# A change to a kernel

A Trainium2 kernel in raw Bass. Each change is traced through the code before it is run; then its result is given, and at the end why.

## The inputs

From the reference program:

~~~python
D_MODEL = 1024
BATCH = 1
SEQ = 256
DEPTH = 2
D_FF = 2816
N_EVEN = (DEPTH + 1) // 2
N_ODD = DEPTH // 2
N_ADA = 9
EPS = 1e-6
NEG_INF = -1e30
Q_BLOCK = 128
CONV_WIDTH = 512
CONV_GROUPS = 8
CONV_TAPS = 3
MLA_HEADS = 8
MLA_NOPE = 64
MLA_ROPE = 32
MLA_V = 64
Q_LORA = 256
KV_LORA = 128
ROPE_THETA = 10000.0
HY_IN = 3 * CONV_WIDTH + Q_LORA + KV_LORA + MLA_ROPE
HY_MIX = CONV_WIDTH + MLA_HEADS * MLA_V
NSA_HEADS = 16
NSA_KV_HEADS = 2
NSA_GROUP = NSA_HEADS // NSA_KV_HEADS
NSA_DK = 64
CMP_BLOCK = 32
CMP_STRIDE = 16
CMP_HID = 128
SLC_BLOCK = 64
N_SEL = 8
WINDOW = 512
FORCE_SCORE = 1e4
NSA_KV_W = 2 * NSA_KV_HEADS * NSA_DK
NSA_IN = NSA_HEADS * NSA_DK + 3 * NSA_KV_W + 3 * NSA_HEADS
N_MIXERS = 2
CONV_WIDTH_2 = 31
N_HEADS = 8
HEAD_DIM = 64
QK_WIDTH = N_HEADS * 2 * HEAD_DIM
V_WIDTH = N_HEADS * 2 * HEAD_DIM
RMS_EPS = 1e-6
SUBLN_EPS = 1e-5
LN_EPS = 1e-5
N_CONV_LAYERS = (DEPTH + 1) // 2
N_ATTN_LAYERS = DEPTH // 2
_drawn_inputs = setup_inputs
def setup_inputs(seed=0):
    out = dict(first_inputs(seed))
    for name, value in second_inputs(seed + 1).items():
        if name != "x":
            out[name + "_2"] = value
    return out
def setup_inputs(seed=0):
    import zlib
    import numpy as np
    out = dict(_drawn_inputs(seed))
    spreads = {}
    factors = {'norm_g': 3.615,
     'hy_q_norm': 8.0,
     'hy_kv_norm': 8.0,
     'nsa_cmp_pe': 21.264,
     'nsa_gate_b': 23.262,
     'attn_lambda_q1_2': 6.694,
     'attn_lambda_q2_2': 3.944,
     'conv_b_pw1_2': 2.667,
     'conv_ln_b_2': 2.809}
    for name, (base, spread) in spreads.items():
        noise = np.random.default_rng([zlib.crc32(name.encode()), seed]).standard_normal(out[name].shape)
        drawn = base * np.exp(spread * noise) if base else spread * noise
        out[name] = __import__('jax').numpy.asarray(drawn.astype(out[name].dtype))
    for name, factor in factors.items():
        out[name] = (out[name] * factor).astype(out[name].dtype)
    return out
~~~

## The kernel

This version passes the check below. Parts that the changes do not touch are left out, as marked.

~~~python
import math
from contextlib import ExitStack
from itertools import groupby
import numpy as np
import concourse.bass as bass
from concourse import mybir
F32 = mybir.dt.float32
F32R = mybir.dt.float32r
BF16 = mybir.dt.bfloat16
I32 = mybir.dt.int32
ALU = mybir.AluOpType
ACT = mybir.ActivationFunctionType
# ... lines 13 to 17 left out
KD = D // P
# ... lines 19 to 24 left out
NADA = 9
PAIR = 4
# ... lines 27 to 66 left out
    def take(self, name, n=1):
        v = self.get(name, 0)
        self[name] = v + n
        return v
def program(nc, x_in, pos_in, vec_in, con_in, ada_in, stream_in, out):
    ctx = ExitStack()
    with ctx:
# ... lines 74 to 83 left out
        ada_acc = sb("ada_acc", [P, PAIR * P])
# ... lines 85 to 99 left out
        cact = sb("cact", [P, 8])
        mod = sb("mod", [P, 2 * NADA * KD])
# ... lines 102 to 135 left out
        M = ps("M", [P, 512])
# ... lines 137 to 146 left out
        ada_mac = sem("ada_mac")
        ada_cols = sem("ada_cols")
# ... lines 149 to 152 left out
        ada_mod = sem("ada_mod")
# ... lines 154 to 156 left out
        sq_ready = sem("sq_ready")
# ... lines 158 to 229 left out
        def modv(layer, j, k=0, n=1):
            at = (layer * NADA + j) * KD + k
            return mod[:, at:at + n]
# ... lines 233 to 261 left out
        ADA_MIX = (14, 15)
# ... lines 263 to 265 left out
        def ada_chunks(buf):
            if buf < 2:
                w = ada_raw[:, buf, :].rearrange("p (k n) -> p k n", k=KD)
# ... lines 269 to 377 left out
        def _(sp):
# ... lines 379 to 384 left out
            def next_slab():
                j = c.take("slab")
                load(j % 3, j, j // 3)
# ... lines 388 to 396 left out
            def load_ada(buf, q, done):
                if done is not None:
                    sp.wait_ge(ada_mac, done)
                sp.dma_start(ada_raw[:, buf, :], ada_in[bass.ds(q, 1), :, :].rearrange("a p n -> (a p) n")
                             ).then_inc(ada_in_[buf], 16)
            def begin():
# ... lines 403 to 411 left out
                sp.wait_ge(ada_mac, KD)
# ... lines 413 to 445 left out
            def hybrid():
# ... lines 447 to 452 left out
                load_ada(0, ADA_MIX[0], KD * (ADA_MIX[0] - ADA_PE))
                some(HY_SLABS[3:9])
                load_ada(0, ADA_MIX[1], KD * (ADA_MIX[1] - ADA_PE))
# ... lines 456 to 468 left out
        def _(pe):
# ... lines 470 to 482 left out
            def begin():
                def acc_cols(q, n, acc):
                    pe.wait_ge(ada_mac, n * KD)
                    for j in range(PAIR):
                        mm = nc.tensor.matmul(first_bank(q)[:, j * WIDE:(j + 1) * WIDE], acc[:, j * P:(j + 1) * P],
                                              one[:, 0:1].to_broadcast([P, WIDE]), start=True, stop=True)
                    mm.then_inc(ada_first, 1)
                def matvec(q, buf):
                    w = ada_chunks(buf)
                    for j in range(PAIR):
                        for k in range(KD):
                            mm = nc.tensor.matmul(first_bank(q)[:, j * WIDE:(j + 1) * WIDE],
                                                  w[k][:, j * P:(j + 1) * P], cact[:, k:k + 1].to_broadcast([P, WIDE]),
# ... lines 496 to 500 left out
                keep_warm(10)
                pe.wait_ge(ada_in_[2], 32)
                matvec(1, 2)
                acc_cols(0, 1, ada_acc)
                tree_sums(hf)
                keep_warm(10)
                acc_cols(2, 2, gf)
                pe.wait_ge(ada_late[0], 16)
                w = ada_chunks(0)
                for j in range(PAIR):
                    for k in range(KD // 2):
                        nc.tensor.matmul(first_bank(3)[:, j * WIDE:(j + 1) * WIDE], w[k][:, j * P:(j + 1) * P],
                                         cact[:, k:k + 1].to_broadcast([P, WIDE]), start=(j == 0 and k == 0), stop=False,
                                         skip_group_check=True)
                spread()
                pe.wait_ge(ada_part, KD // 2)
                for j in range(PAIR):
                    mm = nc.tensor.matmul(first_bank(3)[:, j * WIDE:(j + 1) * WIDE], ada_acc[:, j * P:(j + 1) * P],
                                          one[:, 0:1].to_broadcast([P, WIDE]), start=False, stop=True,
                                          skip_group_check=True)
                mm.then_inc(ada_first, 1)
            def sums(parts, ones_):
                for i, (done, n, sq) in enumerate(parts):
                    pe.wait_ge(done, n)
                    for t in range(TT):
                        mm = nc.tensor.matmul(M[:, t * WIDE:(t + 1) * WIDE], sq[:, t * P:(t + 1) * P], ones_[:, 0:WIDE],
                                              start=(i == 0 and t == 0), stop=(i == len(parts) - 1),
                                              skip_group_check=True)
                mm.then_inc(stat_ready, 1)
            def spread(fill=None):
                if fill:
                    keep_warm(fill[0])
                pe.wait_ge(root_ready, TT * c.take("stat") + TT)
                for t in range(TT):
                    mm = nc.tensor.matmul(N[:, t * P:(t + 1) * P], root[:, t:t + 1].to_broadcast([P, P]),
                                          ident[:, :], start=True, stop=True)
                mm.then_inc(rstd_ready, 1)
                if fill:
                    keep_warm(fill[1])
            def stat(n_chunks, ones_, base=0):
                s0 = c.take("sq", n_chunks)
                sums([(sq_ready, s0 + k + 1, hf[:, base + k, :]) for k in range(n_chunks)], ones_)
                spread()
            def tree_sums(sq):
                s0, p0 = c.take("sq", KD), c.take("pair", 3)
                sums([(sq_ready, s0 + 5, sq[:, 4, :]), (sq_ready, s0 + 6, sq[:, 5, :]),
                      (pair_ready, p0 + 3, sq[:, 0, :]), (sq_ready, s0 + 7, sq[:, 6, :]),
                      (sq_ready, s0 + 8, sq[:, 7, :])], ones[1024])
            def stat_tree(sq):
                tree_sums(sq)
                spread(fill=(4, 5))
            def norm(n):
                if n in DEFERRED:
                    c.take("sq", KD)
# ... lines 555 to 560 stand in the diff
                pe.wait_ge(h_ready, c["h"] - KD + k + 1)
            def unit(slot):
                return [w[slot][:, :].rearrange("p (s k n) -> p k s n", s=2, k=KD // 2) for w in (hi, lo)]
            def mm3_tok(out_, k, t, w_hi, w_lo, start, stop):
                at = slice(t * P, (t + 1) * P)
                nc.tensor.matmul(out_, h_hi[:, k, at], w_hi, start=start, stop=False)
                nc.tensor.matmul(out_, h_hi[:, k, at], w_lo, start=False, stop=False)
                return nc.tensor.matmul(out_, h_lo[:, k, at], w_hi, start=False, stop=stop)
            def up(slot, part):
                w_hi, w_lo = unit(slot)
                for t in range(TT):
                    for kk in range(KD // 2):
                        k = part * KD // 2 + kk
                        mm = mm3_tok(ab_tok[:, t], k, t, w_hi[:, kk], w_lo[:, kk], k == 0, k == KD - 1)
                mm.then_inc(used[slot], 1)
            def first_up():
                c.take("half")
                js = [c.take("slab") for _ in range(2)]
                for part, j in enumerate(js):
                    pe.wait_ge(lo_done[j % 3], j // 3 + 1)
                    w_hi, w_lo = unit(j % 3)
                    for kk in range(KD // 2):
                        k = part * KD // 2 + kk
                        if k:
                            wait_h(k)
                            for t in range(TT):
                                mm = mm3_tok(y_tok[:, t], k, t, w_hi[:, kk], w_lo[:, kk], False, k == KD - 1)
                            continue
                        pe.wait_ge(hh_ready, c["h"] - KD + 1)
                        for t in range(TT):
                            for w in (w_hi, w_lo):
                                nc.tensor.matmul(y_tok[:, t], h_hi[:, 0, t * P:(t + 1) * P], w[:, 0], start=w is w_hi,
                                                 stop=False)
                        wait_h(0)
                        for t in range(TT):
                            nc.tensor.matmul(y_tok[:, t], h_lo[:, 0, t * P:(t + 1) * P], w_hi[:, 0], start=False,
                                             stop=False)
                    mm.then_inc(used[j % 3], 1)
            def turn_gated(done):
                pe.wait_ge(gf_done, done)
                for t in range(TT):
                    for cc in range(2):
                        mm = nc.tensor.transpose(N[:, cc * T + t * P:cc * T + (t + 1) * P],
                                                 gf[:, t * T + cc * P:t * T + (cc + 1) * P], ident[:, :])
                mm.then_inc(g_turned, 1)
            def by_chunk(banks):
                js = [c.take("slab") for _ in banks]
                half = c.take("half") + 1
                pe.wait_ge(hh_ready, c["h"] - KD + 1)
                for i, (j, bank) in enumerate(zip(js, banks)):
                    s_ = j % 3
                    pe.wait_ge(*((lo_half, half) if i else (lo_done[s_], j // 3 + 1)))
                    for cc in range(2):
                        for w in (hi[s_], lo[s_]):
# ... lines 615 to 822 left out
            def hybrid():
# ... lines 824 to 852 left out
                cols(ADA_MIX[0])
# ... lines 854 to 876 left out
                for i in range(4):
                    pe.wait_ge(read_act, q_act + i + 1)
                    pe.wait_ge(read_dve, q_dve + i + 1)
                    outs = halves(banks[i])
                    for cc in range(2):
                        at = (2 * i + cc) * P
                        mm = mm3(outs[cc], w_hi[:, at:at + P], w_lo[:, at:at + P], z_hi[:, 0:T], z_lo[:, 0:T],
                                 True, True)
                    mm.then_inc(res_ready if i < 3 else done, 1)
                    c.take("read_a")
                    keys_read["mla", i] = c["read_a"]
                pe.wait_ge(kr_ready, 2)
                pe.wait_ge(ada_mod, ADA_MIX[0] + 1)
                c.take("read_c", 3)
                def piece(reader, cc):
                    def run():
                        held["reader"] = reader
                        if cc == 0 and reader == "y":
                            pe.wait_ge(cu_done, 3)
                        half(cc)
                    return run
                def out_part(j, chunks):
                    if chunks[0] == 0:
                        held["out", j] = slab()
                    w_hi, w_lo, done = held["out", j]
                    for k in chunks:
                        if k == 0 or k == 2:
                            pe.wait_ge(yc_split, k // 2 + 1)
                        if k >= 4 and j == 0:
                            wait_h(k)
                        th, tl = (((g_hi, g_lo), (z_hi, z_lo))[k // 2] if k < 4 else (h_hi[:, k, :], h_lo[:, k, :]))
                        if k < 4:
                            th, tl = (a[:, k % 2 * T:(k % 2 + 1) * T] for a in (th, tl))
                        for cc in range(2):
                            at = k * 2 * P + cc * P
                            mm = mm3(Y[:, 2 * j + cc, :], w_hi[:, at:at + P], w_lo[:, at:at + P], th, tl,
                                     k == 0 and cc == 0, k == KD - 1, skip_group_check=True)
                    if chunks[-1] == KD - 1:
                        mm.then_inc(done, 1)
                attention(mla_groups(), LEAD["mla"], {
                    0: piece("c", 0), 1: piece("c", 1), 2: piece("y", 0), 3: piece("y", 1), 4: piece("y", 0),
                    5: piece("y", 1), 6: lambda: out_part(0, range(0, 4)), 7: lambda: out_part(1, range(0, 4))})
                pe.wait_ge(o_read, c["batch"])
                for m in range(2):
                    bank = result((h_ready, c["h"] + 2 * m + 2))
                    for cc in range(2):
                        for t in range(TT):
                            at = (2 * m + cc) * P
                            mm = nc.tensor.transpose(bank[:, cc * T + t * P:cc * T + (t + 1) * P],
                                                     ot[:, t, at:at + P], ident[:, :])
                    mm.then_inc(turned, 1)
                c.take("res")
                c["hist"].append(c["hist"][-2])
                c.take("h", 4)
# ... lines 931 to 938 stand in the diff
                def parts(w, outs, which):
                    w_hi, w_lo, done = w
                    for i in which:
                        cc, k = divmod(i, KD)
                        at = k * 2 * P + cc * P
                        mm = mm3(outs[cc], w_hi[:, at:at + P], w_lo[:, at:at + P], h_hi[:, k, :], h_lo[:, k, :],
                                 k == 0, k == KD - 1)
                        if i == 2 * KD - 1:
                            mm.then_inc(done, 1)
                def compressed(kv, between):
                    w_hi, w_lo, done = held["c"] if kv else slab()
                    pe.wait_ge(cmp_in, kv + 1)
                    out_ = (M, N)[kv][:, 0:2 * NCMP]
                    th, tl = ((g_hi, g_lo), (z_hi, z_lo))[kv]
                    for j in range(16):
                        mm = mm3(out_, w_hi[:, j * P:(j + 1) * P], w_lo[:, j * P:(j + 1) * P],
                                 th[:, j * 2 * NCMP:(j + 1) * 2 * NCMP], tl[:, j * 2 * NCMP:(j + 1) * 2 * NCMP],
                                 j == 0, j == 15)
                        if j == 15:
                            mm.then_inc(done, 1)
                        between(j)
                held = {}
                held["w"], held["outs"] = slab(), halves(result("a"))
                parts(held["w"], held["outs"], range(KD))
                def gate_part(k):
                    if k == 0:
                        held["g"] = slab()
                    w_hi, w_lo, done = held["g"]
                    at = k * 2 * P
                    mm = mm3(y_bank(2)[0:48, 0:T], w_hi[:, at:at + 48], w_lo[:, at:at + 48], h_hi[:, k, :], h_lo[:, k, :],
                             k == 0, k == KD - 1)
                    if k == KD - 1:
                        mm.then_inc(done, 1)
                compressed(0, lambda j: parts(held["w"], held["outs"], [KD + j]) if j < KD else gate_part(j - KD))
                held["w"], held["outs"] = slab(), halves(result("a"))
                keys_read["q", 0] = c["read_a"]
                parts(held["w"], held["outs"], range(6))
                pe.wait_ge(gate_copied, 1)
                for t in range(TT):
                    mm = nc.tensor.transpose(y_bank(3)[:, t * 48:(t + 1) * 48], gate_rows[:, t * P:(t + 1) * P],
                                             ident[0:48, 0:48])
                mm.then_inc(gate_turned, 1)
                held["c"] = slab()
                def token_part(i):
                    if i == 0:
                        held["v"], held["vouts"] = slab(), halves(result("d"))
                    w_hi, w_lo, done = held["v"]
                    t, k = divmod(i, KD)
                    mm = mm3(held["vouts"][t], h_hi[:, k, t * P:(t + 1) * P], h_lo[:, k, t * P:(t + 1) * P],
                             w_hi[:, k * 2 * P:(k + 1) * 2 * P], w_lo[:, k * 2 * P:(k + 1) * 2 * P],
                             k == 0, k == KD - 1)
                    if i == 2 * KD - 1:
                        mm.then_inc(done, 1)
                parts(held["w"], held["outs"], range(6, 12))
# ... lines 993 to 1159 left out
        def _(act):
# ... lines 1161 to 1170 left out
            def next_slab():
                if c.get("ahead", 0):
                    c["ahead"] -= 1
                else:
                    j = c.take("slab")
                    split(j % 3, j // 3)
# ... lines 1177 to 1181 left out
            def begin():
                act.wait_ge(vec_loaded, 16)
                nc.scalar.activation(cact[:, :], v("c", 0, 8), ACT.Silu).then_inc(act_ready, 1)
# ... lines 1185 to 1577 left out
                def evict(b_, b0):
                    pair, t = divmod(b_, 2)
                    if pair >= 2 and t == 0:
                        act.wait_ge(ot_ready, pair - 1)
                    at = pair * 2 * P
                    o = out_bank(b0 + b_)[:, 0:2 * P]
                    nc.scalar.activation(ot[:, t, at:at + 2 * P], o, ACT.Copy)
                    for h in range(2):
                        ins = nc.scalar.activation(hf[:, b_, h * P:(h + 1) * P], o[:, h * P:(h + 1) * P], ACT.Square,
                                                   accum_out=head_sq[:, pair % 2, 2 * t + h:2 * t + h + 1])
                    ins.then_inc(o_read, 1)
                beside = {4 * (pair - 1) + i: (lambda run=run, pair=pair: run(pair)) for pair in range(1, 4)
                          for i, run in ((0, queries), (2, keys), (3, values))}
                beside.update({12: lambda: turn_pair(0), 13: lambda: turn_pair(1), 15: sqrt_table})
                attention(diff_groups(), LEAD["diff"], beside, evict)
                act.wait_ge(head_var, 1)
                nc.scalar.activation(rec[:, 0:8], var[:, 0:8], ACT.Sqrt).then_inc(head_root, 1)
                next_slab()
                turn_pair(2)
                turn_pair(3)
                next_slab()
            steps = {"begin": begin, "norm": norm, "ffn": ffn, "add": add, "final": final, "hybrid": hybrid, "nsa": nsa,
                     "conformer": conformer, "diff": diff}
            for kind, *a in plan:
                if kind in steps:
                    steps[kind](*a)
        @block.vector
        def _(dve):
            c = Count()
            def link(ins):
                n = c.take("link") + 1
                ins.then_inc(dve_link, 1)
                dve.wait_ge(dve_link, n)
            def split(slot, n):
                dve.wait_ge(hi_done[slot], n + 1)
                nc.vector.tensor_tensor(lo[slot][:, :], raw[slot][:, :], hi[slot][:, :].bitcast(F32),
                                        ALU.subtract).then_inc(lo_done[slot], 1)
            def next_slab():
                if c.get("ahead", 0):
                    c["ahead"] -= 1
                else:
                    j = c.take("slab")
                    split(j % 3, j // 3)
            def ahead(n=2):
                n = min(n, NSLAB - c.get("slab", 0))
                for _ in range(n):
                    next_slab()
                c["ahead"] = n
            def low_part(j, part):
                slot, at = j % 3, slice(part * SLAB // 2, (part + 1) * SLAB // 2)
                dve.wait_ge(hi_done[slot], j // 3 + 1)
                nc.vector.tensor_tensor(lo[slot][:, at], raw[slot][:, at], hi[slot][:, at].bitcast(F32), ALU.subtract
                                        ).then_inc(lo_done[slot] if part else lo_half, 1)
# ... lines 1631 to 1641 stand in the diff
            def lanes(q):
                dve.wait_ge(ada_mac, q * KD + KD * (1 - ADA_PE))
                nc.vector.tensor_reduce(ada_lane[:, :], ada_acc[:, :].rearrange("p (b i) -> p b i", i=32), AXX, ALU.add,
                                        apply_transpose=True).then_inc(ada_laned, 1)
            def first_mod(q, n):
                dve.wait_ge(ada_first, n)
                nc.vector.tensor_tensor(mod[:, q * PAIR:(q + 1) * PAIR], first_bank(q)[:, 0:PAIR * WIDE:WIDE],
                                        v("ada_b", q * PAIR, PAIR), ALU.add).then_inc(ada_mod, 1)
            def mod_out(q):
                dve.wait_ge(ada_cols, q + (1 - ADA_BEGIN))
                at = q * PAIR
                for quad in range(4):
                    rows = slice(32 * quad, 32 * quad + 32)
                    ins = nc.vector.tensor_tensor(mod[rows, bass.ds(at, PAIR)], M[rows, quad:16:4],
                                                  vec[rows, bass.ds(at + VEC["ada_b"][0], PAIR)], ALU.add)
                ins.then_inc(ada_mod, 1)
            def begin():
                nc.vector.memset(one[:, :], 1.0)
                nc.vector.memset(eps_[:, :], EPS)
                nc.vector.memset(ln_eps[:, :], 1e-5)
                for n, t in ones.items():
                    nc.vector.memset(t[:, :], 1.0 / n)
                nc.vector.memset(pr[:, :, :], 0.0)
                nc.vector.memset(small[:, :], 0.0)
                nc.vector.memset(zero_b[:, :], 0.0).then_inc(const_ready, 1)
                dve.wait_ge(act_ready, 1)
                mac(0, ADA_PE, 0)
                dve.wait_ge(con_loaded, 16)
                con = hf[:, :, :].rearrange("p k t -> p (k t)")
                nc.vector.tensor_copy(ident[:, :], con[:, 0:P])
                for quad in range(4):
                    rows = slice(32 * quad, 32 * quad + 32)
                    nc.vector.tensor_copy(over_quads[rows, :].rearrange("p (b i) -> p b i", b=4),
                                          con[rows, 32 * quad:32 * quad + 32].unsqueeze(1).to_broadcast([32, 4, 32]))
                nc.vector.tensor_copy(ident_b[:, :], con[:, 0:P])
                nc.vector.tensor_copy(causal_b[:, :], con[:, CON["causal"]:CON["causal"] + P])
                nc.vector.tensor_copy(dist_b[:, :, :].rearrange("p a b -> p (a b)"),
                                      con[:, CON["dist"]:CON["dist"] + TT * T])
                nc.vector.tensor_copy(cmp_b[:, :, :].rearrange("p a b -> p (a b)"),
                                      con[:, CON["cmp"]:CON["cmp"] + TT * NCMP])
                for h in range(8):
                    nc.vector.tensor_scalar(slope_b[:, h, :], con[:, 0:P], -SLOPES[h], None, ALU.mult)
                nc.vector.tensor_copy(small[:, 0:4], con[:, CON["row_ok"]:CON["row_ok"] + 4]
                                      ).then_inc(const_ready, 1)
                mac(1, ADA_PE + 1, 0, gf)
                root_of_sqrt()
                first_mod(1, 1)
                first_mod(0, 2)
                first_mod(2, 3)
                next_slab()
                dve.wait_ge(ada_late[1], 16)
                w = ada_chunks(0)
                for k in range(KD // 2, KD):
                    if k == KD // 2:
                        ins = nc.vector.tensor_scalar(ada_acc[:, :], w[k], cact[:, k:k + 1], None, ALU.mult)
                    else:
                        dve.wait_ge(ada_part, k - KD // 2)
                        ins = nc.vector.scalar_tensor_tensor(ada_acc[:, :], w[k], cact[:, k:k + 1], ada_acc[:, :],
# ... lines 1700 to 1705 left out
                c["ada0"] = 1
# ... lines 1707 to 1790 left out
            def norm(n):
# ... lines 1792 to 1796 left out
                if n < 6:
                    l, j = divmod(n, 3)
                    dve.wait_ge(ada_mod, c["mod"])
# ... lines 1800 to 1804 left out
                if n >= 6:
                    second_half()
# ... lines 1807 to 1812 left out
                for k in range(KD + 1):
# ... lines 1814 to 1829 left out
                    if k == 3:
                        second_half()
# ... lines 1832 to 1845 left out
            def ffn(f):
                q0, n_ada = ADA_FFN.get(f, (0, 0))
                a0 = c.take("ada0", n_ada)
# ... lines 1849 to 1860 left out
                def step(i, b, out_, mac_, a, first=False):
# ... lines 1862 to 1868 left out
                    if out_:
                        mod_out(i + (q0 - 2))
                    if mac_:
                        mac(0, i + (q0 - 1), i + (a0 - 1))
# ... lines 1873 to 1882 left out
                if c["slab"] < NSLAB:
                    split(c["slab"] % 3, c["slab"] // 3)
                gate_lo(g0 + NSTEP - 1, z_hi, z_lo)
                if n_ada == NSTEP - 1:
                    c["last_mod"] = q0 + NSTEP - 2
                if n_ada:
                    c["mod"] = q0 + n_ada
            def add(n):
                c.take("x_new", KD)
                half = 0.5 if n % 3 != 1 else 1.0
                j0 = c["slab"]
                n_ahead = min(2, NSLAB - j0)
                yg0 = (n - 6) * KD - 2 * c.get("by_act", 0)
                def gates_():
                    if n < 6:
                        if c.get("last_mod"):
                            mod_out(c.pop("last_mod"))
                        dve.wait_ge(ada_mod, c["mod"])
                        g_src = modv(n // 3, 3 * (n % 3) + 2, 0, KD)
                    else:
                        l, j = divmod(n - 6, 3)
                        g_src = v("mix_post", l * KD, KD) if j == 1 else v("ffn_post", (2 * l + j // 2) * KD, KD)
                    ins = nc.vector.tensor_scalar(gate[:, :], g_src, half, None, ALU.mult)
                    if n >= 6 and n % 3 != 1:
                        ins.then_inc(gate_set, 1)
                        dve.wait_ge(gate_set, c.take("gate_set") + 1)
                    else:
                        link(ins)
                    if n == 7:
                        link(nc.vector.tensor_tensor(gate_bias[:, :], gate[:, :], v("b_pw2", 0, KD), ALU.mult))
                def first_low():
                    if n_ahead:
                        split(j0 % 3, j0 // 3)
                def second_low():
                    if n_ahead:
                        low_part(j0 + 1, 0)
                        c["half_of"] = j0 + 1
                def out_of(b):
                    if n < 6:
                        result_bank(dve, c, n, b)
                    else:
                        dve.wait_ge(sq_ready, SQ_DONE["add", n] - KD + 2 * b + 2)
                    for k in (2 * b, 2 * b + 1):
                        if n < 6:
                            nc.vector.scalar_tensor_tensor(x[:, k, :], Y[:, k, :], gate[:, k:k + 1], x[:, k, :],
                                                           ALU.mult, ALU.add).then_inc(x_new, 1)
                        else:
                            nc.vector.tensor_scalar(hf[:, k, :], Y[:, k, :], gate[:, k:k + 1],
                                                    gate_bias[:, k:k + 1] if n == 7 else None, ALU.mult,
                                                    *([ALU.add] if n == 7 else [])).then_inc(yg_ready, 1)
                if n % 3 == 1:
                    gates_()
                    out_of(0)
                    first_low()
# ... lines 1937 to 1947 stand in the diff
                    out_of(1)
                    out_of(2)
                    if n < 6:
                        out_of(3)
                    second_low()
                c["slab"] += n_ahead
                c["ahead"] = n_ahead
                if n < 6:
                    return
                root_of_sqrt()
                dve.wait_ge(rstd_ready, c["stat"] - c.get("unspread", 0))
                by_act = n % 3 != 1
                if by_act:
                    c.take("by_act")
                for k in range(KD + 2):
                    if k < KD:
                        if by_act and k >= KD - 2:
                            dve.wait_ge(yg_last, 2 * c["by_act"])
                        else:
                            dve.wait_ge(yg_ready, yg0 + k + 1)
                        nc.vector.tensor_tensor(hf[:, k, :], hf[:, k, :], N[:, 0:T], ALU.mult).then_inc(dve_link, 1)
                        c.take("link")
                    if k == 0 or 2 <= k <= KD:
                        j = max(k - 1, 0)
                        dve.wait_ge(dve_link, c["link"] - (1 if 0 < k < KD else 0))
                        nc.vector.tensor_tensor(x[:, j, :], x[:, j, :], hf[:, j, :], ALU.add).then_inc(x_new, 1)
                    if n + 1 in DEFERRED and k >= 2:
                        low_half(n + 1, k - 2)
                    if n + 1 in DEFERRED and k == 4:
                        second_half()
            def final():
                c.take("x_new", KD)
                root_of_sqrt()
                dve.wait_ge(rstd_ready, c["stat"] - c.get("unspread", 0))
                for k in range(KD + 1):
                    if k < KD:
                        nc.vector.scalar_tensor_tensor(x[:, k, :], x[:, k, :], v("final_g", k), N[:, 0:T],
                                                       ALU.mult, ALU.mult).then_inc(x_new, 1)
                    if k >= 1:
                        low_half(6, k - 1)
                    if k == 3:
                        second_half()
            def start_mixer():
                c["base"] = c["slab"] - c["ahead"]
            def ready(j):
                j += c["base"]
                dve.wait_ge(used[j % 3], j // 3 + 1)
            def passing(n=1):
                dve.wait_ge(res_ready, c.take("passing", n) + n)
            def bank():
                return AB[:, c.take("res") % 2, :]
            def halves(bank_):
                return [bank_[:, 0:T], bank_[:, T:2 * T]]
            def reciprocals(bt, n):
# ... lines 2002 to 2057 left out
            def hybrid():
# ... lines 2059 to 2064 left out
                mac(0, ADA_MIX[0], c.take("ada0"))
                lanes(ADA_MIX[0])
# ... lines 2067 to 2095 left out
                nc.vector.tensor_tensor(hf[64:96, 1, :], hf[64:96, 1, :], rstd[64:96, :], ALU.add).then_inc(kr_sum, 1)
                conv_banks = [y_bank(0), y_bank(1), N]
                def conv(n):
                    bk = conv_banks[n] if n < 3 else bank()
                    dve.wait_ge(u_copied, c.take("cu") + 1)
                    nc.vector.tensor_tensor(cu[:, n, 2:T + 2], silu[:, (n % 2) * T:(n % 2 + 1) * T], bk[:, T:2 * T],
                                            ALU.mult).then_inc(cu_done, 1)
                    dve.wait_ge(cu_done, c["cu"])
                    y = hf[:, 4 + n, :]
                    link(nc.vector.tensor_scalar(y, cu[:, n, 0:T], v("hy_conv", n), None, ALU.mult))
                    for tap in (1, 2):
                        link(nc.vector.scalar_tensor_tensor(y, cu[:, n, tap:tap + T], v("hy_conv", tap * 4 + n), y,
                                                            ALU.mult, ALU.add))
                conv(0)
                next_slab()
                dve.wait_ge(kr_sum, 1)
                for at in (64, 96):
                    nc.vector.tensor_copy(kT[at:at + 32, :, :], hf[64:96, 1, :].unsqueeze(1).to_broadcast([32, 8, T])
                                          ).then_inc(kr_ready, 1)
                mod_out(ADA_MIX[0])
                banks = [AB[:, 0, :], AB[:, 1, :], y_bank(2), y_bank(3)]
                for h in range(0, 8, 2):
                    passing() if h < 6 else ready(4)
                    nc.vector.tensor_tensor(qT[64:128, h:h + 2, :],
                                            banks[h // 2][64:128, :].rearrange("p (h t) -> p h t", h=2),
                                            turns_[64:128, :].unsqueeze(1).to_broadcast([64, 2, T]), ALU.mult
                                            ).then_inc(read_dve, 1)
                    c.take("read_d")
                c.take("passing", 5)
                next_slab()
                conv(1)
                next_slab()
                conv(2)
                def batch(t, bt):
                    reciprocals(bt, 8)
                    nc.vector.tensor_tensor(ot[:, t, 0:512].rearrange("p (h n) -> p h n", h=8),
                                            out_bank(bt)[:, :].rearrange("p (h n) -> p h n", h=8),
                                            rec[:, 0:8].unsqueeze(2).to_broadcast([P, 8, 64]), ALU.mult
                                            ).then_inc(o_read, 1)
                def y_conv(m):
                    return hf[:, 4 + 2 * m:6 + 2 * m, :].rearrange("p k t -> p (k t)")
                def gate_b(m):
                    ready(8 + m)
                    nc.vector.tensor_tensor(y_conv(m), bank(), y_conv(m), ALU.mult).then_inc(yc_done, 1)
                def gated_low(m):
                    dve.wait_ge(yc_hi, m + 1)
                    nc.vector.tensor_tensor((g_lo, z_lo)[m][:, :], y_conv(m), (g_hi, z_hi)[m][:, :].bitcast(F32),
                                            ALU.subtract).then_inc(yc_split, 1)
                attention(mla_groups(), LEAD["mla"], batch, {
                    0: next_slab, 1: next_slab, 2: lambda: conv(3), 3: lambda: (next_slab(), gate_b(0)),
                    4: lambda: (next_slab(), gated_low(0)), 5: lambda: gate_b(1), 6: lambda: gated_low(1)})
                c.take("hh", 4)
                c.take("h", 4)
# ... lines 2149 to 2159 stand in the diff
                nc.vector.memset(kt3[0:64, :, 1, :], 0.0)
                nc.vector.memset(kt3[64:128, :, 0, :], 0.0).then_inc(kt_zeroed, 1)
                nc.vector.tensor_reduce(head_of, ident[0:4 * NCMP, 0:4 * NCMP].rearrange("p (u n) -> p u n", u=4), AXX,
                                        ALU.add).then_inc(dve_link, 1)
                of_heads = c.take("link") + 1
                for _ in range(3):
                    next_slab()
                def block_low(kv):
                    dve.wait_ge(cmp_hi, kv + 1)
                    th, tl = ((g_hi, g_lo), (z_hi, z_lo))[kv]
                    nc.vector.tensor_tensor(tl[:, 0:32 * NCMP], blocks[kv], th[:, 0:32 * NCMP].bitcast(F32),
                                            ALU.subtract).then_inc(cmp_in, 1)
                for kv in range(2):
                    next_slab()
                    if kv:
                        block_low(0)
                    dve.wait_ge(cmp_copied, kv + 1)
                    src = (silu, gf)[kv][:, :].rearrange("p (g n j s) -> p g j n s", g=2, j=8, s=2)
                    to = blocks[kv].rearrange("p (j n g) -> p g j n", n=NCMP, g=2)
                    for half in range(2):
                        at = kv * 32 + half * 16
                        pe_ = vec[:, VEC["pe"][0] + at:VEC["pe"][0] + at + 16:2].unsqueeze(2).to_broadcast([P, 8, NCMP])
                        for g in range(2):
                            ins = nc.vector.tensor_tensor(to[:, g, 8 * half:8 * half + 8, :],
                                                          src[:, g, :, half:half + NCMP, 0], pe_, ALU.add)
                    ins.then_inc(blk_ready, 1)
                block_low(1)
                c.take("res", 3)
                for _ in range(3):
                    next_slab()
                dve.wait_ge(gate_turned, 1)
                nc.vector.tensor_tensor(gates[:, :, :], y_bank(3)[:, 0:96].rearrange("p (a b) -> p a b", a=TT),
                                        v("gate_b", 0, 48).unsqueeze(1).to_broadcast([P, TT, 48]), ALU.add
                                        ).then_inc(gate_in, 1)
                next_slab()
                dve.wait_ge(gate_ready, 1)
                for t in range(TT):
                    g0 = gates[:, t, 0:48:3]
                    link(nc.vector.tensor_scalar(g0, g0, small[:, t:t + 1], None, ALU.mult))
                next_slab()
                ready(8)
                nc.vector.tensor_copy(vt[:, :, 0:2 * P], bank().rearrange("p (a b) -> p a b", a=TT)
                                      ).then_inc(read_dve, 1)
                c.take("read_d")
                def compressed_values():
                    c.take("passing")
                    passing()
                    dve.wait_ge(dve_link, of_heads)
                    bk = N[:, P:2 * P]
                    for g in range(2):
                        ins = nc.vector.tensor_tensor(
                            vblk[g].rearrange("p (u d) -> p u d", u=4),
                            bk[0:4 * NCMP, g * 64:(g + 1) * 64].unsqueeze(1).to_broadcast([4 * NCMP, 4, 64]),
# ... lines 2213 to 2368 left out
            c["mod"] = 4
# ... lines 2370 to 2396 left out
def all_slabs(i):
    for layer in range(2):
        for half in range(2):
            w13 = i["ff_w13"][layer, half]
            if half:
# ... lines 2402 to 2417 left out
                else:
                    w = i["nsa_w_in"][0]
                    yield from wide(w[:, 0:1024])
                    kc, vc, ks, vs, kw, vw = (w[:, 1024 + n * P:1024 + (n + 1) * P] for n in range(6))
                    for a in (kc, vc, ks, kw):
# ... lines 2423 to 2483 left out
~~~

## The check

Each version is built for the chip and then run in the instruction-level simulator with its race detector on. The run must end, and the outputs must be finite and agree with the reference within bounds. A version can fail by a data race, a semaphore race, a deadlock, NaN or inf, wrong values, a read of memory that it has not written, or a refusal by the build. The simulator fills memory that was never written with NaN and refuses most reads of bytes that still belong to an earlier tile.

## Change 1, to the kernel above

~~~diff
--- before.py
+++ after.py
@@ -555,6 +555,8 @@
                 elif n >= 6:
                     stat(KD, ones[1024])
                 elif n:
+                    if n == 2:
+                        pe.wait_ge(ada_mod, ADA_MIX[1] + 1)
                     stat_tree(hf)
                 c.take("h", KD)
             def wait_h(k):
@@ -931,8 +933,8 @@
                 out_part(0, range(4, KD))
                 out_part(1, range(4, KD))
                 out_part(2, range(KD))
+                out_part(3, range(KD))
                 cols(ADA_MIX[1])
-                out_part(3, range(KD))
             def nsa():
                 by_chunk([y_bank(0), y_bank(1)])
                 features(halves(result("a")))
@@ -1631,11 +1633,12 @@
             def second_half():
                 if "half_of" in c:
                     low_part(c.pop("half_of"), 1)
-            def mac(buf, q, n, acc=ada_acc):
+            def mac(buf, q, n, acc=ada_acc, ks=range(KD)):
                 dve.wait_ge(ada_in_[buf], n * 16 + 16)
                 w = ada_chunks(buf)
-                nc.vector.tensor_scalar(acc[:, :], w[0], cact[:, 0:1], None, ALU.mult).then_inc(ada_mac, 1)
-                for k in range(1, KD):
+                if ks[0] == 0:
+                    nc.vector.tensor_scalar(acc[:, :], w[0], cact[:, 0:1], None, ALU.mult).then_inc(ada_mac, 1)
+                for k in ks[ks[0] == 0:]:
                     dve.wait_ge(ada_mac, q * KD + (k - ADA_PE * KD))
                     nc.vector.scalar_tensor_tensor(acc[:, :], w[k], cact[:, k:k + 1], acc[:, :],
                                                    ALU.mult, ALU.add).then_inc(ada_mac, 1)
@@ -1937,11 +1940,15 @@
                     out_of(1)
                     if n < 6:
                         out_of(2)
+                        if "mix_mod" in c:
+                            mod_out(c["mix_mod"])
+                            c["mod"] = c.pop("mix_mod") + 1
+                        out_of(3)
                     second_low()
-                    second_half()
                     if n >= 6:
+                        second_half()
                         out_of(2)
-                    out_of(3)
+                        out_of(3)
                 else:
                     gates_()
                     out_of(0)
@@ -2149,11 +2156,13 @@
                 turn(4, first=4)
                 c.take("res")
                 next_slab()
-                next_slab()
-                mac(0, ADA_MIX[1], c.take("ada0"))
+                n_mix = c.take("ada0")
+                mac(0, ADA_MIX[1], n_mix, ks=range(0, 3))
+                next_slab()
+                mac(0, ADA_MIX[1], n_mix, ks=range(3, KD))
                 lanes(ADA_MIX[1])
-                mod_out(ADA_MIX[1])
-                c["mod"] = ADA_MIX[1] + 1
+                c["mod"] = ADA_MIX[1]
+                c["mix_mod"] = ADA_MIX[1]
             def nsa():
                 start_mixer()
                 kt3 = kT[:, :, :].rearrange("p (g m) t -> p g m t", m=2)
~~~

### Trace

1. The hunks, in order.
- H1, PE `norm`: for n == 2, adds `pe.wait_ge(ada_mod, 16)` before `stat_tree(hf)`, which writes bank M.
- H2, PE `hybrid`: `cols(15)` moves after `out_part(3, range(KD))`. It touches M, `ada_cols`, the Y banks and slab order.
- H3, DVE `mac`: new `ks` range. It touches `ada_mac`, `ada_acc` and `ada_in_`.
- H4, DVE `add`, branch n % 3 == 1: for n < 6, `mod_out(15)` and `c["mod"] = 16` come after `out_of(2)`, `out_of(3)` moves before `second_low()`, and `second_half()` is dropped. For n >= 6 the order is unchanged.
- H5, DVE `hybrid`: `mac(15)` is split around a `next_slab()`, `mod_out(15)` leaves, and `c["mod"]` becomes 15.

2. Constants. KD = 8 and PAIR = 4. `mod_out(q)` writes `mod` columns 4q..4q+3, so q = 15 writes 60..63. `begin` makes four `ada_mod` increments (`c["mod"] = 4`), and PE's `wait_ge(ada_mod, ADA_MIX[0] + 1)` fits the rule that `mod_out(q)` brings the count to q+1. The new 16 therefore means `mod_out(15)` has completed.

3. H3 counts. Let B = (15 − ADA_PE)·8.
- First call, `range(0, 3)`: `ks[0] == 0` is True, so k = 0 runs as `tensor_scalar` (count B+1). `ks[True:]` is `range(1, 3)`. k = 1 waits B+1 and gives B+2; k = 2 waits B+2 and gives B+3.
- Second call, `range(3, 8)`: `ks[False:]` is the whole range. k = 3 waits B+3, k = 5 waits B+5, and k = 7 waits B+7 and gives B+8.
- `lanes(15)` waits 15·8 + 8(1 − ADA_PE) = B+8, which is exactly reached.
- `n_mix` is taken once, so both calls wait for the same `ada_in_[0]` value and `ada0` advances by one as before.
- The `split` between the two calls touches only `lo`, `raw` and `hi`, so `ada_acc` stays intact.

4. Does the earlier k = 0 write to `ada_acc` race `lanes(14)`'s read? `mod_out(14)` waited on `ada_cols`, signalled by PE's `cols(14)`, and that wait precedes `mac(15)` in DVE order. The body of `cols` is left out, but `lanes` is what raises `ada_laned`, and the move crosses only one `split`, whose wait is on ACT's `hi_done`.

5. Is the `ada_in_[0]` wait, now one slab earlier, a cycle? SP runs `load_ada(0, 15, ...)` after `some(HY_SLABS[3:9])`, waiting on `ada_mac` from `mac(14)`. That load precedes the output-projection slabs in SP order, and DVE has already split the first of those. The load was issued before the wait is reached.

6. H5, which `mod` columns does `add(1)` read? `gates_` reads `modv(0, 5, 0, 8)`, columns (0·9+5)·8 = 40..47, which come from q = 10 and 11. It waits `ada_mod >= c["mod"]` = 15, met by `mod_out(14)`. Columns 60..63 are not needed there. `norm(2)` uses j = 6 and 7, columns 48..63, so it does need q = 15. H4 sets `c["mod"] = 16` inside `add(1)`, and `norm(2)` runs `dve.wait_ge(ada_mod, c["mod"])` on that value before reading. The write to 60..63 is ordered before its first read.

7. Can the wait for 15 be met by a different increment? `gates_` precedes `mod_out(15)` in DVE's in-order queue, so the count cannot pass 15 before the wait. PE's wait for 16 follows PE's own wait for 15 in `hybrid`, and DVE's increments to 15 and 16 are separated by DVE's wait at 15. The next increment, `mod_out(16)`, needs a later `cols` that PE issues after this wait.

8. H2/H4, deadlock.
- PE order: out_part 2, out_part 3, `cols(15)`, then `norm(2)`, which waits `ada_mod` 16.
- DVE order: the split feeding out_part 2, mac k 0..2, the split feeding out_part 3, mac k 3..7, `lanes(15)`, then `add(1)`: `out_of(0)`, `first_low()`, `out_of(1)`, `out_of(2)`, `mod_out(15)`, `out_of(3)`.
- `first_low` splits the first slab after the mixer. Its slot was last used by out_part 1, whose `done` fires before `cols(15)`.
- `cols(15)` needs only `lanes(15)` and out_part 3, both independent of `add(1)`.
- `second_low` needs the slot of out_part 2, also freed earlier.
- `mod_out(15)` needs nothing from PE's `norm(2)`, so the chain closes without a cycle.

9. Bank M, reader side. `mod_out(15)` reads `M[rows, quad:16:4]` after `wait_ge(ada_cols, 16 − ADA_BEGIN)`, with `ada_cols` raised by `cols(15)`. The next printed PE write to M is `sums` in `stat_tree` of `norm(2)`. Its first part waits only for `sq_ready` s0+5 (chunk 4), which follows `out_of(2)` and is now earlier than `mod_out(15)`. Without more, the matmul could overlap the read, which the Trainium skill, "PSUM — Partial Sum Buffer", states raises a collision for two engines in one bank and quadrant. H1's wait for 16 closes it. The increment rides on the fourth quad's read, the last of four in DVE's FIFO queue, in the form every `mod_out` uses.

10. Other PE writes between `cols(15)` and that wait. `keep_warm` is left out, and its target bank is not visible. In the printed lines it is called only in `begin` and in `spread` when `fill` is given, which `stat_tree` reaches after the wait. `cols(15)` moves later relative to earlier readers of M, which only widens that gap. `out_of(2)` reads Y chunks 4 and 5 while out_part 3 writes chunks 6 and 7, a different pair, under the unchanged `result_bank` wait.

11. Dropped `second_half()` for n = 1 and n = 4. `second_low` leaves `c["half_of"]` set. `norm` contains `if k == 3: second_half()`, which pops it and raises `lo_done` for that slot. The other branch of `add` already ends on `second_low()` with no `second_half()` and depends on this line.
- Consumer: `first_up` waits `lo_done` for part 0, then `wait_h(1..3)`, then `lo_done` for part 1.
- DVE reaches k == 3 of `norm` without needing PE's part 1, so the wait is met.
- Is `lo[slot]` free? PE's use of that slot ended before the `hi_done` that `low_part` waits on again.
- The indentation of line `if k == 3` matches `if n >= 6` inside the loop body; the lines around it are left out.

12. n = 4 (after nsa): "mix_mod" was popped in `add(1)`, so only `out_of(3)` moves ahead of `second_low()`. `x_new` still counts chunks 0..7 in order, and the ACT waits are unchanged. The n = 7 and n = 10 order is identical to before. No new operand, buffer or engine appears.

13. Weighing. The counts of `ada_mac`, `ada_mod` and `lo_done` match their waits, and no cycle forms in the printed lines. The riskiest new access is `mod_out(15)` reading M just before `norm(2)`'s sums write it, closed by `pe.wait_ge(ada_mod, ADA_MIX[1] + 1)`. The next is the read of columns 60..63, closed by `c["mod"] = 16`. Residual risk lies in the unprinted `cols`, `result_bank` and ACT-side reads of `mod`. The forecast is a pass.

Verdict before the run: it passes the check (chance of passing: 80 in 100).

### Result

The version passed the check. It also gave the right result on a Trainium2 chip.

## Why change 1 passed

A near version failed with a data race:

~~~text
PsumBankConflict: PSUM bank conflict (core 0): PE WRITE(M) and the earlier DVE READ(M) both use PSUM bank 6, partitions 0-31, and nothing orders them: the earlier instruction is DVE instruction #410 and engine PE is only synchronized with DVE instructions through #408.
Prior Instruction I-11637 : DVE TensorTensor wait:S[ada_cols]>=12 out=[dt.float32@mod_set+60:[[144, 32], [1, 4]]] in=[dt.float32@M_set:[[512, 32], [4, 4]], dt.float32@vec_set+68:[[924, 32], [1, 4]]] op=AluOpType.add 
[cut]
~~~

From that version to this one:

~~~diff
--- before.py
+++ after.py
@@ -556,4 +556,6 @@
                     stat(KD, ones[1024])
                 elif n:
+                    if n == 2:
+                        pe.wait_ge(ada_mod, ADA_MIX[1] + 1)
                     stat_tree(hf)
                 c.take("h", KD)
~~~

The exposed place is bank M. The change moves `mod_out(c["mix_mod"])` into `add`, after `out_of(2)`, while `stat_tree(hf)` in PE's `norm(2)` starts writing M in `sums` once `sq_ready` reaches `s0 + 5`. That count, raised in left-out lines, likely follows the `x_new` increments of `out_of(2)`, so it says nothing about the later DVE read of `M[rows, quad:16:4]`.

The near version lacked `pe.wait_ge(ada_mod, ADA_MIX[1] + 1)`. Its message shows a PE write to M, bank 6, partitions 0-31, against I-11637, DVE instruction #410, with PE synchronized only through #408. That instruction waits on `ada_cols>=12` and writes `mod_set+60`, which is `at = 15 * PAIR`, the first quad of `mod_out(15)`. The PE write is cut from the message and is likely the first matmul of `sums`.

The rule comes from the message and from the Trainium skill, "PSUM — Partial Sum Buffer": two engines in one bank and quadrant at once collide, so a semaphore must order them. In the code, `mod_out(15)` brings `ada_mod` to 16 on its fourth read, and PE waits for 16 before `stat_tree`. In the earlier kernel `mod_out(ADA_MIX[1])` stood at the end of `hybrid`, ahead of every `out_of` in DVE's queue, so the `sq_ready` waits likely covered it.

The trace in hindsight. Step 9 decided it: it named the read of M by `mod_out(15)` against `sums` in `norm(2)` and the wait for 16 that orders them, the pair the near version's message points to. One line of step 11 is false: in `norm`, `if n >= 6` stands before the loop, at the depth of `for k in range(KD + 1)`, and `if k == 3` stands one level deeper, inside the loop body. The step's conclusion holds, since `if k == 3: second_half()` sits directly in the loop body. Steps 4, 5, 8, 10 and 11 rested on left-out lines (`cols`, the SP order, `result_bank`, `keep_warm`, the loop of `norm`), and step 9 took the link from `out_of(2)` to `sq_ready` from unprinted ACT code. The simulator pass settles those doubts, and the ACT-side reads of `mod`, for the check; the chip run gave the right result as well.

To carry over. When a VectorE read of a PSUM bank is moved later in its queue, find the next matmul that writes that bank and check that a wait ahead of it in PE's queue counts, directly or through another engine's wait, an increment carried by the moved read, by a later VectorE compute instruction or by a VectorE drain after the read. A wait met by earlier VectorE instructions no longer covers it.
